# A change to a kernel

A Trainium2 kernel in Tile. Each change is traced through the code before it is run; then its result is given, and at the end why.

## The inputs

From the reference program:

~~~python
D_MODEL = 1024
BATCH = 1
SEQ = 512
DEPTH = 2
DEC_BATCH = 8
DEC_SEQ = 4
PAST_LEN = 4096
PAGE_SIZE = 128
N_META = 16
S5_WIDTH = 768
S5_GROUP = 16
S5_GROUPS = S5_WIDTH // S5_GROUP
S5_STATE = 64
LRU_WIDTH = 768
LRU_BLOCK = 64
LRU_BLOCKS = LRU_WIDTH // LRU_BLOCK
LRU_CONV = 4
LRU_C = 8.0
RET_HEADS = 8
RET_DK = 64
RET_DV = 128
RET_QK = RET_HEADS * RET_DK
RET_V = RET_HEADS * RET_DV
RET_CHUNK = 128
ROPE_BASE = 10000.0
N_BRANCH = 3
D_FF = 2816
FFN_CONV = 3
EPS = 1e-6
IN_SPLITS = (S5_WIDTH, LRU_WIDTH, LRU_WIDTH, RET_QK, RET_QK, RET_V, RET_V, N_BRANCH * D_MODEL)
D_IN = S5_WIDTH + 2 * LRU_WIDTH + 2 * RET_QK + 2 * RET_V + N_BRANCH * D_MODEL
kernel_name = 'hybrid_s5_rglru_retention_step'
F32 = jnp.float32
~~~

The reference program's inputs, by name, type and shape:

~~~text
x_prompt: float32 [1, 512, 1024]
x_sample: float32 [8, 4, 1024]
state_s5_re: float32 [2, 8, 48, 64]
state_s5_im: float32 [2, 8, 48, 64]
state_lru: float32 [2, 8, 768]
cache_lru_conv: float32 [2, 8, 3, 768]
state_ret: float32 [2, 8, 8, 64, 128]
cache_ffn_conv: float32 [2, 8, 2, 2816]
meta_tokens: float32 [16, 1024]
g_pre_mix: float32 [2, 1024]
g_post_mix: float32 [2, 1024]
g_pre_ffn: float32 [2, 1024]
g_post_ffn: float32 [2, 1024]
w_in: float32 [2, 1024, 8448]
s5_a_re: float32 [2, 48, 64]
s5_a_im: float32 [2, 48, 64]
s5_log_step: float32 [2, 48]
s5_b_re: float32 [2, 48, 64, 16]
s5_b_im: float32 [2, 48, 64, 16]
s5_c_re: float32 [2, 48, 16, 64]
s5_c_im: float32 [2, 48, 16, 64]
s5_d: float32 [2, 768]
s5_w_glu: float32 [2, 768, 768]
s5_b_glu: float32 [2, 768]
lru_conv_w: float32 [2, 4, 768]
lru_conv_b: float32 [2, 768]
lru_w_a: float32 [2, 12, 64, 64]
lru_b_a: float32 [2, 768]
lru_w_x: float32 [2, 12, 64, 64]
lru_b_x: float32 [2, 768]
lru_lam: float32 [2, 768]
ret_norm_g: float32 [2, 1024]
w_branch_a: float32 [2, 768, 1024]
w_branch_b: float32 [2, 768, 1024]
w_branch_c: float32 [2, 1024, 1024]
w_out: float32 [2, 1024, 1024]
ffn_w_up: float32 [2, 1024, 5632]
ffn_conv_w: float32 [2, 3, 2816]
ffn_conv_b: float32 [2, 2816]
ffn_w_down: float32 [2, 2816, 1024]
~~~

## The kernel

This version passes the check below. Parts that the changes do not touch are left out, as marked.

~~~python
import math
from contextlib import ExitStack
import numpy as np
import concourse.bass as bass
import concourse.tile as tile
from concourse import mybir
from concourse._compat import with_exitstack
FT = mybir.dt.float32
FR = mybir.dt.float32r
AF = mybir.ActivationFunctionType
OP = mybir.AluOpType
PSUM = bass.MemoryType.PSUM
DRAM = bass.MemoryType.DRAM
DEPTH = 2
D = 1024
NT = 560
NP = 528
H = 280
DFF = 2816
NF = 22
EPS = 1e-6
C = 112
MAGIC = 12582912.0
FGRP = (7, 7, 8)
LPH = (1, 1, 2, 2)
NTC = 6
SWAP = 3
ANGLES = (1, 2, 3, 4, 8, 16, 32, 64, 128, 256, 512)
_VEC = [("g_pre_mix", 8), ("g_post_mix", 8), ("g_pre_ffn", 8), ("g_post_ffn", 8), ("s5_d", 24), ("b_glu", 6),
# ... lines 30 to 35 left out
NVEC = _n
_CST = [("ident", 128), ("cos", NT), ("sin", NT), ("causal", C), ("smask", C), ("rowf", 16), ("kdec", 16), ("kds", 64), ("g1", 16), ("g2", 16),
# ... lines 38 to 42 left out
NCST = _n
def _order():
# ... lines 45 to 48 left out
        for _ in range(LPH[hp]):
# ... lines 50 to 59 left out
    o += [("wo", m) for m in range(8)]
    j0 = 0
    for gi, gn in enumerate(FGRP):
        for j in range(j0, j0 + gn):
            o += [("uf", j), ("gf", j)] if j == SWAP else [("gf", j), ("uf", j)]
        o += [("dn", gi * 8 + m) for m in range(8)]
        j0 += gn
    return o
ORDER = _order()
SIX = ("glu", "ba", "bb")
WA_IDX = {c: i for i, c in enumerate(c for c in ORDER if c[0] not in SIX + ("dn",))}
# ... lines 71 to 73 left out
def tile_hybrid_decoder(ctx: ExitStack, tc: tile.TileContext, I, O, cfg=None):
    nc = tc.nc
    cfg = cfg or {}
    depth = cfg.get("depth", DEPTH)
    clk = dict(V=0.0, A=0.0, G=0.0, P=0.0, D=0.0, set=None, used=0.0)
    SETS = {AF.Tanh: (1, 2), AF.Exp: (3, 1), AF.Gelu_apprx_tanh: (2,), AF.Ln: (3,), AF.Sqrt: (4,)}
    class Paced:
        def __init__(self, engine, key):
            self.engine, self.key = engine, key
        def __getattr__(self, name):
            f, key = getattr(self.engine, name), self.key
            def call(out, *a, **k):
                if name == "preload_act_table_set":
                    if clk["set"] != 3:
                        clk["set"] = 3
                        clk["A"] = max(clk["A"], clk["P"]) + 1.3
                        f(out)
                    return
                n = 1
                for d in out.shape[1:]:
                    n *= d
                if key == "P":
                    src = k["rhs"] if name == "matmul" else out
                    clk["P"] += n * (0.42e-3 if src.dtype == FR else 1.7e-3) + 0.005
                elif key == "D":
                    clk["used"] = max(clk["used"], max(clk["P"], clk["V"], clk["A"]) + 2.5)
                else:
                    if key == "A":
                        c = 0.1 + n * 0.83e-3
                        if name == "activation":
                            t = SETS.get(a[1], ())
                            if t and clk["set"] not in t:
                                c += 1.3
                                clk["set"] = t[0]
                    elif key == "V":
                        c = 0.07 + n * (6.4e-3 if name == "reciprocal" else 1.04e-3)
                    else:
                        c = 0.1 + n * (165e-3 if k.get("op") == OP.pow else 1e-3)
                    clk[key] = max(clk[key], clk["P"]) + c
                    clk["used"] = max(clk["used"], clk[key])
                return f(out, *a, **k)
            return call
    V, A, G, P, SP = (Paced(e, k) for e, k in ((nc.vector, "V"), (nc.scalar, "A"), (nc.gpsimd, "G"), (nc.tensor, "P"), (nc.sync, "D")))
    NHL, NRAW = cfg.get("NHL", 4), cfg.get("NRAW", 2)
    NG, NQ, NX = cfg.get("NG", 45), cfg.get("NQ", 10), cfg.get("NX", 3)
    cpool = ctx.enter_context(tc.tile_pool(name="cpool", bufs=1))
    ring = ctx.enter_context(tc.tile_pool(name="ring", bufs=1))
    gen = ctx.enter_context(tc.tile_pool(name="gen", bufs=1))
    dram = ctx.enter_context(tc.tile_pool(name="dram", bufs=1, space=DRAM))
    pm = ctx.enter_context(tc.tile_pool(name="pm", bufs=1, space=PSUM))
    ctx.enter_context(tc.manual_schedule())
    cnt = [0]
    def nm(name):
        cnt[0] += 1
        return f"{name}_{cnt[0]}"
    used = dict(n=8, side=False)
    def slot(name, dt=FT):
        room(1)
        used["n"] += 1
        return gen.tile([128, NT], dt, name=nm(name), tag="s", bufs=NG)
    def drop(n=1):
        used["n"] -= n
    def pad_tile(name):
        return gen.tile([128, 592], FT, name=nm(name), tag="pad", bufs=3)
    def main_ps():
        return pm.tile([128, 512], FT, name=nm("pm"), tag="m", bufs=4)
    def side_ps(tag="x"):
        return pm.tile([128, 512], FT, name=nm("px"), tag=tag, bufs=2)
    def tt(o, a, b, op=OP.mult, e=V):
        e.tensor_tensor(o, a, b, op=op)
    def ts(o, a, s1, op0, s2=None, op1=None):
        if op1 is None:
            V.tensor_scalar(o, a, s1, None, op0=op0)
        else:
            V.tensor_scalar(o, a, s1, s2, op0=op0, op1=op1)
    def stt(o, a, s, b, op0, op1):
        V.scalar_tensor_tensor(o, a, s, b, op0=op0, op1=op1)
    x0 = []
    for k in range(8):
        x0.append(gen.tile([128, NT], FT, name=f"x{k}", tag="s", bufs=NG))
    vec = [cpool.tile([128, NVEC], FT, name=f"vec{l}") for l in range(depth)]
    SP.dma_start(vec[0], I["vec"][0])
    cst = cpool.tile([128, NCST], FT, name="cst")
    def cc(name):
        o, w = CO[name]
        return cst[:, o:o + w]
    def vv(l, name):
        o, w = VO[name]
        return vec[l][:, o:o + w]
# ... lines 163 to 172 left out
    onesm = cpool.tile([128, 128], FT, name="onesm")
    V.memset(onesm, 1.0 / D)
    epsc = cpool.tile([128, 1], FT, name="epsc")
    V.memset(epsc, EPS)
    etile = cpool.tile([128, 24], FT, name="etile")
    V.memset(etile, math.e)
    mhalf = cpool.tile([128, 10], FT, name="mhalf")
# ... lines 180 to 192 left out
    live, liveX = set(), set()
    st = {"raw": 0, "hi": 0, "next": 0, "pool": None, "ahead": 1}
    def issue_raw(upto):
        while st["raw"] <= min(upto, len(chunks) - 1):
            i = st["raw"]
            src = chunks[i][1]
            t = ring.tile([128, 1024], FT, name=f"wr{i}", tag="raw", bufs=NRAW)
            SP.dma_start(t[:, :src.shape[-1]], src)
            raws[i] = t
            st["raw"] += 1
    def late():
        while lates:
            lates.pop(0)()
    def free_pairs():
        return NHL - len(live) + (NX - len(liveX) if st["pool"] is not None else 0)
    def issue_hi():
        i = st["hi"]
        late()
        issue_raw(i)
        n = chunks[i][1].shape[-1]
        if st["pool"] is not None and len(liveX) < NX:
            liveX.add(i)
            pool, b, x = st["pool"], NX, "x"
        else:
            live.add(i)
            pool, b, x = ring, NHL, ""
        hi = pool.tile([128, 1024], FR, name=f"wh{i}", tag="hi" + x, bufs=b)
        lo = pool.tile([128, 1024], FR, name=f"wl{i}", tag="lo" + x, bufs=b)
        r = raws.pop(i)
        A.copy(hi[:, :n], r[:, :n])
        def lo_part():
            V.tensor_tensor(lo[:, :n], r[:, :n], hi[:, :n].bitcast(FT), op=OP.subtract)
            issue_raw(i + NRAW)
        lates.append(lo_part)
        convs[i] = (hi, lo)
        st["hi"] += 1
    def prefetch():
        while free_pairs() > 0 and st["hi"] < min(len(chunks), st["next"] + st["ahead"]):
            issue_hi()
    def weights(tag):
        i = st["next"]
        assert chunks[i][0][0] == tag, (chunks[i][0], tag)
        st["next"] += 1
        prefetch()
        assert i in convs, (i, live)
        if st["hi"] == i + 1:
            late()
        return i, convs[i]
    def release(i):
        live.discard(i)
        liveX.discard(i)
        convs.pop(i)
    side = []
    SLACK, DEEP, SHALLOW = cfg.get("slack", 0.6), cfg.get("deep", 6.0), cfg.get("shallow", 6.0)
    def start(g, low=False):
        s = [g, clk["P"], low, 0]
        side.append(s)
        return s
    def step(s):
        clk["used"] = clk["P"]
        used["side"] = True
        if cfg.get("verbose") == 2:
            print("step", s[0].__name__, "chunk", st["next"], "P %.1f V %.1f A %.1f ready %.1f" % (clk["P"], clk["V"], clk["A"], s[1]), "used", used["n"])
        try:
            s[3] = next(s[0]) or 0
        except StopIteration:
            side.remove(s)
            return
        finally:
            used["side"] = False
        s[1] = clk["used"] + SLACK
    def pump():
        for s in sorted(side, key=lambda s: s[2]):
            if (s in side and s[1] <= clk["P"] and used["n"] + s[3] <= NG
                    and max(clk["V"], clk["A"]) - clk["P"] < (SHALLOW if s[2] else DEEP)):
                step(s)
    def force(but=None):
        for s in sorted(side, key=lambda s: (s[2], s[1])):
            if s is not but and used["n"] + s[3] <= NG:
                step(s)
                return
        assert False, ("no room", used["n"])
    def room(n):
        while used["n"] + n > NG:
            assert not used["side"]
            force()
    def finish(s, what=""):
        if cfg.get("verbose"):
            print("finish", what, s in side, "chunk", st["next"], "t", clk["P"], clk["V"], clk["A"], used["n"], flush=True)
        while s in side:
            clk["P"] = max(clk["P"], s[1])
            if used["n"] + s[3] > NG:
                force(s)
            else:
                step(s)
    pend = []
    def flush(keep=0):
        while len(pend) > keep:
            pend.pop(0)()
    def split(src, hi, lo, sl, scale=None):
        if scale is None:
            A.copy(hi[:, sl], src[:, sl])
            V.tensor_tensor(lo[:, sl], src[:, sl], hi[:, sl].bitcast(FT), op=OP.subtract)
        else:
            A.activation(hi[:, sl], src[:, sl], AF.Copy, scale=scale)
            V.scalar_tensor_tensor(lo[:, sl], src[:, sl], scale, hi[:, sl].bitcast(FT), op0=OP.mult, op1=OP.subtract)
    HS = [slice(0, H), slice(H, NT)]
    ALL = slice(0, NT)
    def wd(h):
        return HS[h].stop - HS[h].start
    def both():
        return slice(HS[0].start, NT)
    def half(w, rhs, h, evac):
        whi, wlo = w
        n = len(rhs)
        ps = main_ps()[:, :wd(h)]
        for k, (xh, xl) in enumerate(rhs):
            ws = slice(k * 128, k * 128 + 128)
            P.matmul(ps, lhsT=whi[:, ws], rhs=xh[:, HS[h]], start=k == 0, stop=False)
            P.matmul(ps, lhsT=whi[:, ws], rhs=xl[:, HS[h]], start=False, stop=False)
            P.matmul(ps, lhsT=wlo[:, ws], rhs=xh[:, HS[h]], start=False, stop=k == n - 1)
            if k == (n - 1) // 2 and n > 2:
                flush()
                pump()
# ... lines 317 to 320 left out
    def unit(tag, rhs, evac, done=None):
        i, w = weights(tag)
        for h in range(2):
            half(w, rhs, h, evac)
        release(i)
        if done is not None:
            pend.append(done)
    def halves_apart(units, between):
        held = []
# ... lines 330 to 335 left out
        for i, w, rhs, evac, done in held:
            half(w, rhs(), 1, evac)
            release(i)
            prefetch()
            if done is not None:
                pend.append(done)
    def in_turn(units):
        for tag, rhs, evac, done in units:
            unit(tag, rhs(), evac, done)
    def log_exp():
        A.preload_act_table_set("natural_log_exp_and_others")
    def rstd(acc, h, r, by=None):
        s, n = HS[h], wd(h)
        r = r[:, s]
        ps = side_ps()[:, :n]
        P.matmul(ps, lhsT=onesm, rhs=acc[:, s], start=True, stop=True)
        yield 1
        t = slot("rt")[:, :n]
        if by is not None:
            tt(ps, ps, by[:, s])
            tt(ps, ps, by[:, s])
# ... lines 357 to 361 left out
        stt(r, t, -3.0, r, OP.add, OP.mult)
        if by is not None:
            tt(r, r, by[:, s])
        drop()
    def sq_of(src, h, ps=None):
        q = slot("sq")
        A.activation(q[:, :wd(h)], src[:, HS[h]] if ps is None else ps, AF.Square)
        return q
    def acc_sq(acc, q, h, first):
        s = HS[h]
        if first:
            V.tensor_copy(acc[:, s], q[:, :wd(h)])
        else:
            tt(acc[:, s], acc[:, s], q[:, :wd(h)], OP.add)
        drop()
    def scaled_split(x, k, hs, g, h):
        s = HS[h]
        if hs[k] is None:
            hs[k] = (slot("hh", FR), slot("hl", FR))
        A.activation(hs[k][0][:, s], x[:, s], AF.Copy, scale=g[:, k:k + 1])
        stt(hs[k][1][:, s], x[:, s], g[:, k:k + 1], hs[k][0][:, s].bitcast(FT), OP.mult, OP.subtract)
    def chain(N, h, src, f, g, sums, by, dst):
        s, n = HS[h], wd(h)
        yield 5
# ... lines 386 to 419 left out
    def until(N, what, h):
        while N[what] < h:
            c = next(c for c in N["gens"] if c in side)
            clk["P"] = max(clk["P"], c[1])
            if used["n"] + c[3] > NG:
                force(c)
            else:
                step(c)
    def norm_of(hs, g):
        return dict(hs=hs, g=g, sums=slot("sums"), r=slot("rn"), split=-1, ready=-1, gens=[])
    def by_column(N, h, out, ps, cols=None):
        until(N, "ready", h)
        tt(out, ps, N["r"][:, HS[h]] if cols is None else cols(N["r"][:, HS[h]]))
    def s5_prep(l, p):
        def t24(name, n=24):
            return cpool.tile([128, n], FT, name=f"{name}{l}", tag=name)
# ... lines 436 to 516 left out
        tt(t1, nr, li)
        tt(ci, ci, t1, OP.subtract)
        tt(ci, ci, den)
        yield 0
# ... lines 521 to 524 left out
        tt(v3(t2), v3(bim), b3(ci))
        tt(bbr, bbr, t2[:, :384], OP.subtract)
        yield 0
        tt(v3(bbi), v3(bim), b3(cr))
# ... lines 529 to 532 left out
        def table(name, n, bases):
# ... lines 534 to 539 left out
            for j in bases:
                m = min(w, n - w)
                br, bi = (x[:, j * 24:j * 24 + 24, None].to_broadcast([128, 24, m]) for x in (cs, sn))
                u3 = u[:, :24 * m].rearrange("p (a m) -> p a m", m=m)
                tt(r3[:, :, w:w + m], r3[:, :, 0:m], br)
                tt(u3, i3[:, :, 0:m], bi)
                tt(r3[:, :, w:w + m], r3[:, :, w:w + m], u3, OP.subtract)
                tt(i3[:, :, w:w + m], i3[:, :, 0:m], br)
                tt(u3, r3[:, :, 0:m], bi)
# ... lines 549 to 551 left out
            p[name] = (r3, i3)
        yield from table("tB", 16, (3, 4, 5, 6))
        yield from table("tA", 9, (7, 8, 9, 10))
        hn, t8 = t24("hn", 384), t2
        w3 = lambda a, j: a[:, j * 192:j * 192 + 192].rearrange("p (a s) -> p a s", s=8)
        a4r, a4i = (x[:, 72:96, None].to_broadcast([128, 24, 8]) for x in (ar, ai))
        tt(w3(hn, 0), w3(h0, 0), a4r)
        tt(w3(t8, 0), w3(h0, 1), a4i)
        tt(hn[:, 0:192], hn[:, 0:192], t8[:, 0:192], OP.subtract)
        tt(w3(hn, 1), w3(h0, 0), a4i)
        tt(w3(t8, 0), w3(h0, 1), a4r)
# ... lines 563 to 568 left out
    def s5_gen(l, sp, p, ud, zd, qt):
        X = {}
        Bk = [sp.tile([128, 256], FT, name=nm("Bk")) for j in range(2)]
        CA = [[sp.tile([128, 320], FT, name=nm("CA")) for j in range(2)] for i in range(2)]
        Dt = [sp.tile([128, 256], FT, name=nm("Dt")) for i in range(2)]
        for t in Bk + CA[0] + CA[1] + Dt:
            G.memset(t, 0.0)
        def build_T(n):
            a0 = 2 * n
            Ar, Ai = (t[:, a0:a0 + 2, :, None].to_broadcast([128, 2, 9, 16]) for t in p["tA"])
            Br, Bi = (t[:, a0:a0 + 2, None, :].to_broadcast([128, 2, 9, 16]) for t in p["tB"])
            Tc, Ts, u = qt("Tc"), qt("Ts"), qt("Tu")
            f = lambda t: t.rearrange("p (a x y) -> p a x y", a=2, x=9)
            tt(f(Tc), Ar, Br)
            tt(f(u), Ai, Bi)
            tt(Tc, Tc, u, OP.subtract)
            u = qt("Tu")
            tt(f(Ts), Ar, Bi)
            tt(f(u), Ai, Br)
            tt(Ts, Ts, u, OP.add)
            X[n] = dict(T=(Tc, Ts))
        def cmul_bd(dst, j0, nj, src, coef, conj):
            (sr, si), (pr, pi) = src, coef
            w = nj * 32
            t = [qt("cm") for _ in range(4)]
            f = lambda a: a[:, :w].rearrange("p (a j i) -> p a j i", a=2, i=16)
            S = lambda a: a[:, :, None, :].to_broadcast([128, 2, nj, 16])
            K = lambda a: a[:, :, :, None].to_broadcast([128, 2, nj, 16])
            tt(f(t[0]), S(sr), K(pr))
            tt(f(t[1]), S(si), K(pi))
            tt(f(t[2]), S(sr), K(pi))
            tt(f(t[3]), S(si), K(pr))
            for g in range(2):
                s = slice(64 * g, 64 * g + 64)
                d = lambda a: a.rearrange("p (a j g i) -> p a j g i", a=2, g=2, i=16)[s, :, j0:j0 + nj, g, :]
                if conj:
                    tt(d(dst[0]), f(t[0])[s], f(t[1])[s], OP.add)
                    tt(d(dst[1]), f(t[3])[s], f(t[2])[s], OP.subtract)
                else:
                    tt(d(dst[0]), f(t[0])[s], f(t[1])[s], OP.subtract)
                    tt(d(dst[1]), f(t[2])[s], f(t[3])[s], OP.add)
        def pair16(t, n):
            return t[:, 32 * n:32 * n + 32].rearrange("p (a i) -> p a i", i=16)
        def put_bd(dst, j0, src):
            for j in range(2):
                for g in range(2):
                    s = slice(64 * g, 64 * g + 64)
                    A.copy(dst[j].rearrange("p (a j g i) -> p a j g i", a=2, g=2, i=16)[s, :, j0, g, :], src[j][s])
        def build_B(n):
            a0 = 2 * n
            bb = [pair16(t, n) for t in p["bb"]]
            put_bd(Bk, 3, bb)
            br = [qt("br") for _ in range(2)]
            for j in range(2):
                f = lambda t: t[:, :256].rearrange("p (a k x) -> p a k x", a=2, k=4)
                A.copy(f(br[j]), f(Bk[j])[:, :, 3, None, :].to_broadcast([128, 2, 4, 32]))
            X[n]["br"] = br
            rev = [x.rearrange("p (j a) -> p a j", a=24)[:, a0:a0 + 2, 2::-1] for x in (p["ar"], p["ai"])]
            cmul_bd(Bk, 0, 3, bb, rev, False)
        def build_C(n):
            a0 = 2 * n
            c2 = [pair16(t, n) for t in p["c"]]
            put_bd(CA[n % 2], 0, c2)
            co = [x.rearrange("p (j a) -> p a j", a=24)[:, a0:a0 + 2, :] for x in (p["ar"], p["ai"])]
            cmul_bd(CA[n % 2], 1, 4, c2, co, True)
        def pe_W(n):
            ca = CA[n % 2]
            pt, pk = side_ps("z"), side_ps("z")
            for j in range(2):
                for a in range(2):
                    o = (j * 2 + a) * 128
                    P.transpose(pt[:, o:o + 128], Bk[j][:, a * 128:a * 128 + 128], ident)
            for a in range(2):
                for j in range(2):
                    P.matmul(pk[:, a * 128:a * 128 + 128], lhsT=X[n]["br"][j][:, a * 128:a * 128 + 128],
                             rhs=ca[j][:, a * 160:a * 160 + 128], start=j == 0, stop=j == 1)
            X[n]["pW"] = (pt, pk)
        def evac_W(n):
            pt, pk = X[n].pop("pW")
            W1 = [qt("W1") for _ in range(2)]
            A.copy(W1[0][:, :256], pt[:, 0:256])
            A.copy(W1[1][:, :256], pt[:, 256:512])
            d = Dt[n % 2].rearrange("p (a x) -> p a x", a=2)
            k3 = pk[:, :256].rearrange("p (a x) -> p a x", a=2)
            for k in range(4):
                s = slice(32 * k, 32 * k + 32)
                A.copy(d[s, :, 32 * k:128], k3[s, :, 0:128 - 32 * k])
            X[n]["W1"] = W1
        def load_V(m):
            v3 = slot("V").rearrange("p (a c) -> p a c", c=140)
            for k in range(4):
                SP.dma_start(v3[32 * k:32 * k + 32], ud[m].rearrange("(a q) k c -> k q a c", q=32)[k])
            X["V", m] = v3
        def V2(n, a):
            return X["V", n // 2][:, (n % 2) * 2 + a, :]
        k3 = lambda t: t[:, :282].rearrange("p (a c) -> p a c", a=2)
        g3 = lambda t: t[:, :264].rearrange("p (a c) -> p a c", a=2)
        f3 = lambda t: t[:, :280].rearrange("p (a c) -> p a c", a=2)
        def pe_Y(n):
            py = side_ps("z")
            hr, hi = X[n]["H"]
            ca, d = CA[n % 2], Dt[n % 2]
            for a in range(2):
                o = py[:, a * 140:a * 140 + 140]
                P.matmul(o, lhsT=ca[0][:, a * 160 + 32:a * 160 + 160], rhs=k3(hr)[:, a, 0:140], start=True, stop=False)
                P.matmul(o, lhsT=ca[1][:, a * 160 + 32:a * 160 + 160], rhs=k3(hi)[:, a, 0:140], start=False, stop=False)
                P.matmul(o, lhsT=d[:, a * 128:a * 128 + 128], rhs=V2(n, a), start=False, stop=True)
            X[n]["py"] = py
        def evac_Y(n):
            py = X[n]["py"]
            z = qt("z")
            for a in range(2):
                stt(z[:, a * 140:a * 140 + 140], V2(n, a), vv(l, "s5_d")[:, 2 * n + a:2 * n + a + 1],
                    py[:, a * 140:a * 140 + 140], OP.mult, OP.add)
            A.activation(z[:, :280], z[:, :280], AF.Gelu_apprx_tanh)
            X[n]["z"] = z
        def put_z(n):
            SP.dma_start(zd[n // 2][:, (n % 2) * 2:(n % 2) * 2 + 2, :], f3(X[n]["z"]))
            X.pop(n)
            if n % 2:
                X.pop(("V", n // 2))
                drop()
        yield 1
        load_V(0)
        build_T(0)
        yield 0
        build_B(0)
        yield 0
        build_C(0)
        yield 0
        pe_W(0)
        yield 0
        evac_W(0)
        t0 = clk["P"]
        for n in range(12):
            while clk["P"] < t0 + n * cfg.get("pace", 0):
                yield 0
            yield 0
            m, x = n // 2, X[n]
            a0 = 2 * n
            psr, psi = side_ps("z"), side_ps("z")
            for ps, w in ((psr, x["W1"][0]), (psi, x["W1"][1])):
                for a in range(2):
                    P.matmul(ps[:, a * 140:a * 140 + 140], lhsT=w[:, a * 128:a * 128 + 128], rhs=V2(n, a), start=True, stop=True)
            x.pop("W1")
            yield 0
            Tc, Ts = (t.rearrange("p (a c) -> p a c", a=2)[:, :, 0:132] for t in x["T"])
            Sr, Si = f3(psr)[:, :, 8:140], f3(psi)[:, :, 8:140]
            t1, t2, t3, t4 = (qt("r") for _ in range(4))
            tt(g3(t1), Sr, Tc)
            tt(g3(t4), Sr, Ts)
            tt(g3(t2), Si, Ts)
            tt(g3(t3), Si, Tc)
            hn = p["hn"]
            for j, ps in enumerate((psr, psi)):
                o = hn[:, j * 192 + a0 * 8:j * 192 + a0 * 8 + 16].rearrange("p (a s) -> p a s", s=8)
                tt(o, o, f3(ps)[:, :, 0:8], OP.add)
            yield 0
            tt(t1[:, :264], t1[:, :264], t2[:, :264], OP.add)
            tt(t3[:, :264], t3[:, :264], t4[:, :264], OP.subtract)
            yield 0
            zr, zi = t2, t4
            for a in range(2):
                e4 = p["E"][:, 72 + a0 + a:73 + a0 + a].to_broadcast([128, 132])
                for z, q in ((zr, t1), (zi, t3)):
                    V.tensor_tensor_scan(z[:, a * 132:a * 132 + 132], e4, q[:, a * 132:a * 132 + 132], 0.0, op0=OP.mult, op1=OP.add)
            hr, hi = qt("Hr"), qt("Hi")
            x["H"] = (hr, hi)
            for j, t in enumerate((hr, hi)):
                G.memset(k3(t)[:, :, 8:9], 0.0)
                A.copy(k3(t)[:, :, 0:8], p["h0"][:, j * 192 + a0 * 8:j * 192 + a0 * 8 + 16].rearrange("p (a s) -> p a s", s=8))
            if n:
                pe_Y(n - 1)
            yield 1
            if n % 2 == 0 and m + 1 < 6:
                load_V(m + 1)
            tt(g3(t1), g3(zr), Tc)
            tt(g3(t3), g3(zi), Ts)
            tt(k3(hr)[:, :, 9:141], g3(t1), g3(t3), OP.subtract)
            yield 0
            tt(g3(t1), g3(zr), Ts)
            tt(g3(t3), g3(zi), Tc)
            tt(k3(hi)[:, :, 9:141], g3(t1), g3(t3), OP.add)
            for j, t in enumerate((hr, hi)):
                A.copy(p["fin"][:, j * 24 + a0:j * 24 + a0 + 2], k3(t)[:, :, 140])
            if n:
                yield 0
                evac_Y(n - 1)
                yield 0
                put_z(n - 1)
            if n + 1 < 12:
                yield 0
                build_T(n + 1)
                yield 0
                build_B(n + 1)
                yield 0
                build_C(n + 1)
                yield 0
                pe_W(n + 1)
                yield 0
                evac_W(n + 1)
        yield 0
        pe_Y(11)
        yield 0
        evac_Y(11)
        yield 0
        put_z(11)
        SP.dma_start(O["s5p"][l], p["fin"])
        SP.dma_start(O["s5s"][l], p["hn"])
    def lru_prep(l, q):
        def t6(name, n=6):
            return cpool.tile([128, n], FT, name=f"{name}{l}", tag=name)
# ... lines 781 to 784 left out
        e, s, z, r, m = t6("le"), t6("lls"), t6("lz"), t6("lrr"), t6("lm")
        stt(e, lam, -1.0, lam, OP.mult, OP.max)
        ts(e, e, -1.0, OP.mult)
        G.tensor_tensor(e, etile[:, :6], e, op=OP.pow)
# ... lines 789 to 798 left out
        stt(r, r, 1.0, s, OP.add, OP.mult)
        ts(m, lam, -1.0, OP.mult, 0.0, OP.max)
        stt(r, r, 2.0, m, OP.mult, OP.add)
        sp2, ha, hx = t6("sp2"), t6("ha"), t6("hx")
# ... lines 803 to 809 left out
    def lru_gen(l, q, j, xp, X, before):
        raw = ring.tile([128, 256], FT, name=nm("lwr"), tag="lwr", bufs=1)
# ... lines 812 to 826 left out
        yield 2
        while before is not None and not before["gated"]:
            yield 2
        hi = ring.tile([128, 256], FR, name=nm("lwh"), tag="lwh", bufs=1)
        lo = ring.tile([128, 256], FR, name=nm("lwl"), tag="lwl", bufs=1)
        A.copy(hi, raw)
        xh, xl = slot("xch", FR), slot("xcl", FR)
        V.tensor_copy(xh, xc)
        tt(xl, xc, xh.bitcast(FT), OP.subtract)
        tt(lo, raw, hi.bitcast(FT), OP.subtract)
        yield 2
        tr, ti = slot("ltr"), slot("lti")
        for t, wo, b in ((tr, 0, q["ha"]), (ti, 128, q["hx"])):
            pss = [main_ps()[:, :H] for _ in range(2)]
            for h, ps in enumerate(pss):
                s = slice(h * H, h * H + H)
                P.matmul(ps, lhsT=hi[:, wo:wo + 128], rhs=xh[:, s], start=True, stop=False)
                P.matmul(ps, lhsT=hi[:, wo:wo + 128], rhs=xl[:, s], start=False, stop=False)
                P.matmul(ps, lhsT=lo[:, wo:wo + 128], rhs=xh[:, s], start=False, stop=True)
            def evac(t=t, b=b, pss=pss):
                for h, ps in enumerate(pss):
                    A.activation(t[:, h * H:h * H + H], ps, AF.Tanh, bias=b[:, j:j + 1], scale=0.5)
                X["evac"] = X.get("evac", 0) + 1
            pend.append(evac)
            n = X.get("evac", 0)
            yield 0
            while X.get("evac", 0) == n:
                yield 0
        X["gated"] = True
        drop(2)
        sp2, sm2 = q["sp2"][:, j:j + 1], q["sm4"][:, j:j + 1]
# ... lines 858 to 894 left out
    def ret_gen(l, hp, T, ycd, rp, before):
        kf, qf = T["k"], T["q"]
        hs = slice(2 * hp, 2 * hp + 2)
        def swapped(t):
            s = slot("rs")
            for a, b in ((0, 32), (32, 0), (64, 96), (96, 64)):
                SP.dma_start(s[a:a + 32], t[b:b + 32])
            return s
        def vs(c, h):
            return T["v"][c // 2][:C, (c % 2) * 256 + h * 128:(c % 2) * 256 + h * 128 + 128]
# ... lines 905 to 916 left out
        while before is not None and before in side:
# ... lines 918 to 969 left out
        S = rp["S"]
# ... lines 971 to 981 left out
        of = []
        def outs(c, po):
            M = C if c < 4 else 80
# ... lines 985 to 996 left out
        def stats(c0, n, po):
            of.append(slot("of"))
            A.copy(of[-1][:C, :n * 256], po[:C, :n * 256])
            for i in range(2 * n):
                V.bn_stats(bn[:C, (c0 * 2 + i) * 6:(c0 * 2 + i) * 6 + 6], po[:C, i * 128:i * 128 + 128])
# ... lines 1002 to 1072 left out
    xmid = dram.tile([128, 8, NT], FT, name="xmid")
    xnext = dram.tile([128, 8, NT], FT, name="xnext")
    def strided_evac(dst4, ps, h, op=A.copy):
        if h == 0:
            op(dst4[:, :, 8:78], ps, lambda a: a.rearrange("p (c k) -> p k c", k=4))
        else:
            op(dst4[:, :, 78:140], ps, lambda a: a[:, :248].rearrange("p (c k) -> p k c", k=4))
            op(dst4[:, :, 0:8], ps, lambda a: a[:, 248:280].rearrange("p (c k) -> p k c", k=4))
    def pad_evac(t, ps, h, hist, N):
        w = hist + 4
        s = HS[h]
        if h == 0:
            by_column(N, h, t[:, hist + s.start:hist + s.stop], ps)
        else:
            n = NP - s.start
            by_column(N, h, t[:, hist + s.start:hist + NP], ps[:, :n], lambda a: a[:, :n])
            v = lambda a: a[:, n:].rearrange("p (s t) -> p s t", t=4)
            by_column(N, h, t[:, hist + NP:hist + NP + 8 * w].rearrange("p (s t) -> p s t", t=w)[:, :, hist:], v(ps), v)
# ... lines 1091 to 1094 left out
            def ev(h, ps, box=box):
                if "t" not in box:
                    box["t"] = slot("u").rearrange("p (k c) -> p k c", k=4)
                strided_evac(box["t"], ps, h, lambda o, ps, f: by_column(N, h, o, f(ps), f))
            def done(box=box, m=m):
                def put():
                    yield 0
                    SP.dma_start(ud[m], box.pop("t"))
                    drop()
                puts.append(start(put()))
            us.append(("u", lambda: N["hs"], ev, done))
        return us
    def k_or_q(T, n, hs):
        def ev(h, ps):
            if n not in T:
                T[n] = slot(n + "f")
            A.copy(T[n][:, HS[h]], ps)
        return (n, lambda: hs, ev, None)
# ... lines 1113 to 1115 left out
        def then():
            until(N, "split", 1)
            between()
            st["pool"] = None
            st["ahead"] = NHL + NX
# ... lines 1121 to 1131 left out
    udd = [[dram.tile([128, 4, 140], FT, name=f"ud{l}_{m}") for m in range(6)] for l in range(depth)]
    TT = [dict() for _ in range(depth)]
    preps = []
    def start_preps(l, low):
        preps[:] = [start(s5_prep(l, pp[l]), low), start(lru_prep(l, qq[l]), low)]
# ... lines 1137 to 1150 left out
    with ExitStack() as ph:
        st["pool"] = ph.enter_context(tc.tile_pool(name="boot", bufs=1))
        N = norm_of([None] * 8, vv(0, "g_pre_mix"))
# ... lines 1154 to 1164 left out
        def u0_between():
            drop(8)
            SP.dma_start(cst, I["cst"])
            for l in range(1, depth):
                SP.dma_start(vec[l], I["vec"][l])
                ts(vec[l][:, 0:32], vec[l][:, 0:32], -0.5, OP.mult)
            start_preps(0, False)
        first_units(N, udd[0], TT[0], u0_between)
        x0 = None
    for l in range(depth):
# ... lines 1175 to 1177 left out
        with ExitStack() as ph:
            sp = ph.enter_context(tc.tile_pool(name=f"s5p{l}", bufs=1))
            def hslot(name):
                return sp.tile([128, 288], FT, name=nm(name), tag="q", bufs=NQ)
            zd = [dram.tile([128, 4, 140], FT, name=f"zd{l}_{m}") for m in range(6)]
            yd = [dram.tile([128, NT], FT, name=f"yd{l}_{m}") for m in range(6)]
            ycd = [dram.tile([128, NT], FT, name=f"ycd{l}_{m}") for m in range(8)]
            def s5_all():
                while preps[0] in side or any(u in side for u in puts):
                    yield 0
                yield from s5_gen(l, sp, p, udd[l], zd, hslot)
            s5 = start(s5_all(), True)
            rp = dict(qd=sp.tile([128, 64], FT, name=f"qd{l}"), qm=[sp.tile([128, 448], FT, name=f"qm{l}{h}") for h in range(2)],
                      kd4=sp.tile([128, 128], FT, name=f"kd4{l}"), k4=sp.tile([128, 128], FT, name=f"k4{l}"),
                      fin=sp.tile([128, 128], FT, name=f"fin{l}"),
                      S=[sp.tile([128, 256], FT, name=f"S{l}{c}") for c in range(4)],
                      bn=sp.tile([128, 60], FT, name=f"bn{l}"), mv=sp.tile([128, 20], FT, name=f"mv{l}"),
                      rn=sp.tile([128, 10], FT, name=f"rn{l}"), nb=sp.tile([128, 10], FT, name=f"nb{l}"))
# ... lines 1196 to 1203 left out
            rtok = sp.tile([128, 5], FT, name=f"rtok{l}")
# ... lines 1205 to 1207 left out
            def lru_units(j):
# ... lines 1209 to 1214 left out
                X = dict(yd=yd[j], gated=False)
                bef = lx[-1][0] if lx else None
                def go():
                    X["gen"] = start(lru_gen(l, q, j, xp, X, bef))
                unit("xb", hs, lambda h, ps: pad_evac(xp, ps, h, 3, N), go)
                def ev(h, ps):
                    if h == 0:
                        X["g"] = slot("gb")
                    by_column(N, h, ps, ps)
                    A.activation(X["g"][:, HS[h]], ps, AF.Gelu_apprx_tanh)
# ... lines 1225 to 1227 left out
            for hp in range(4):
                T = TT[l] if hp == 0 else {}
# ... lines 1230 to 1249 left out
                            def ev(ps=ps, c0=c0, c1=c, T=T):
                                T["v"].append(slot("v"))
                                for i in range(c1 - c0 + 1):
                                    A.activation(T["v"][-1][:C, i * 256:i * 256 + 256], ps[:C, i * 256:i * 256 + 256], AF.Copy,
                                                 scale=rtok[:C, c0 + i:c0 + i + 1])
# ... lines 1255 to 1262 left out
                    def ev(h, ps, box=box):
                        if h == 0:
                            box["t"] = slot("sg")
                        t = box["t"][:, HS[h]]
                        by_column(N, h, ps, ps)
                        A.activation(t, ps, AF.Tanh, scale=0.5)
                        stt(t, t, 1.0, ps, OP.add, OP.mult)
# ... lines 1270 to 1275 left out
                def ev(h, ps):
                    if "t" not in box:
                        box["t"] = new("tg")
                    t = box["t"]
                    by_column(N, h, ps, ps)
                    if n == "ta":
                        strided_evac(t.rearrange("p (k c) -> p k c", k=4), ps, h,
                                     lambda o, ps, f: A.activation(o, f(ps), AF.Tanh, scale=0.5))
                    else:
                        A.activation(t[:, HS[h]], ps, AF.Tanh, scale=0.5)
                unit(n, hs, ev)
                return box
            def load_split(srcs, out, scale=None):
                for src in srcs:
                    yield 3
                    t = slot("y")
                    SP.dma_start(t, src)
                    yield 2
                    a, b = slot("yh", FR), slot("yl", FR)
                    split(t, a, b, ALL, scale)
                    drop()
                    out.append((a, b))
# ... lines 1298 to 1305 left out
                def ev(h, ps, m=m):
                    t = mt[m] = box[m]["t"]
                    stt(t[:, HS[h]], t[:, HS[h]], 1.0, ps, OP.add, OP.mult)
# ... lines 1309 to 1322 left out
                def ev(h, ps, m=m, box=box):
                    stt(ps, box["t"][:, HS[h]], 1.0, ps, OP.add, OP.mult)
                    tt(mt[m][:, HS[h]], mt[m][:, HS[h]], ps, OP.add)
# ... lines 1326 to 1331 left out
        with ExitStack() as ph:
            glp = ph.enter_context(tc.tile_pool(name=f"glu{l}", bufs=1))
            def gslot(name, dt=FT):
                return glp.tile([128, NT], dt, name=nm(name), tag="g", bufs=13)
# ... lines 1336 to 1342 left out
            def split_z():
                for t in zt:
                    yield 2
                    a, b = slot("zh", FR), slot("zl", FR)
                    split(t, a, b, ALL)
                    zh.append((a, b))
# ... lines 1349 to 1352 left out
                def ev(h, ps, m=m):
                    A.activation(ps, ps, AF.Tanh, bias=p["hg"][:, m:m + 1], scale=0.5)
                    stt(zt[m][:, HS[h]], ps, 1.0, zt[m][:, HS[h]], OP.add, OP.mult)
# ... lines 1356 to 1366 left out
            def split_m(i):
                a, b = slot("mh", FR), slot("ml", FR)
                split(mt[i], a, b, ALL, 0.5)
                drop()
                mh[i] = (a, b)
            for m in range(8):
                def ev(h, ps, m=m):
                    stt(ps, ta[m]["t"][:, HS[h]], 1.0, ps, OP.add, OP.mult)
                    for lo, hi, c0, c1 in ((0, NP, 8, 140), (NP, NT, 0, 8)):
                        uv = mt[m][:, lo:hi].rearrange("p (c k) -> p k c", k=4)[:, 2 * h:2 * h + 2, :]
                        tt(uv, uv, ps.rearrange("p (k c) -> p k c", k=2)[:, :, c0:c1], OP.add)
                def done(m=m):
                    if m < 2:
                        drop()
                    split_m(m)
# ... lines 1382 to 1390 left out
        with ExitStack() as ph:
            st["pool"] = fp = ph.enter_context(tc.tile_pool(name=f"ffn{l}", bufs=1))
# ... lines 1393 to 1402 left out
            def out_unit(m):
                def ev(h, ps):
                    if ft[m] is None:
                        ft[m] = slot("fo")
                    A.copy(ft[m][:, HS[h]], ps)
                    acc_sq(acc, sq_of(None, h, ps), h, m == 0)
                return ("wo", lambda: mh, ev, None)
# ... lines 1410 to 1413 left out
            def put_mid(t, k, h):
                SP.dma_start(xmid[:, k, HS[h]], t[:, HS[h]])
            def put_next(t, k, h):
                SP.dma_start(xnext[:, k, HS[h]], t[:, HS[h]])
            def put_y(t, k, h):
                a, b = max(HS[h].start, 16), HS[h].stop
                SP.dma_start(O["y"][:, k * (NT - 16) + a - 16:k * (NT - 16) + b - 16], t[:, a:b])
            N = M = norm_of(mh, vv(l, "g_pre_ffn"))
            def mid(h):
                N["gens"].append(start(chain(M, h, xsrc, ft, gpo, acc, None, put_mid)))
# ... lines 1424 to 1428 left out
            ch = fp.tile([128, 44 * 8], FT, name=f"fch{l}")
            SP.dma_start(ch, I["ffnc"][l])
            oc = fp.tile([128, 22 * 18], FT, name=f"foc{l}")
# ... lines 1432 to 1449 left out
            def up_units(j, apart):
                B = {}
                def ev_g(h, ps):
                    if h == 0:
                        gp = B["gp"] = pad_tile("gp")
                        V.memset(gp[:, c0:c0 + 2], 0.0)
                        A.copy(gp[:, 530:578].rearrange("p (s t) -> p s t", t=6)[:, :, 0:2],
                               ch[:, j * 16:j * 16 + 16].rearrange("p (s t) -> p s t", t=2))
                    pad_evac(B["gp"], ps, h, 2, M)
                def put(src, sl):
                    tt(B["t"][:, sl], B["t"][:, sl], src)
                    split(B["t"], *fh[j], sl)
                def both_in():
                    fh[j] = (slot("fh", FR), slot("fl", FR))
                    put(B["u"][:, both()], both())
                    drop(2)
                def done_g():
                    t = slot("ga")
                    conv_act(j, B.pop("gp"), t)
                    B["t"] = t
                    if B.get("full"):
                        both_in()
                def ev_u(h, ps):
                    if apart:
                        if h == 0:
                            B["u"] = slot("uf")
                        A.copy(B["u"][:, HS[h]], ps)
                        return
                    if h == 0:
                        fh[j] = (slot("fh", FR), slot("fl", FR))
                    put(ps, HS[h])
                def done_u():
                    if not apart:
                        drop()
                    elif "t" in B:
                        both_in()
                    else:
                        B["full"] = True
# ... lines 1488 to 1491 left out
            def up_between():
                until(M, "split", 1)
                drop(9)
            halves_apart(ups[:nah], up_between)
            nxt = nah
            for gi, gn in enumerate(FGRP):
# ... lines 1498 to 1508 left out
                def dn_unit(m):
                    def ev(h, ps, gi=gi, final=final):
                        s = HS[h]
                        if gi == 0:
                            if h == 0:
                                part[m] = slot("part")
                            A.copy(part[m][:, s], ps)
                        else:
                            tt(part[m][:, s], part[m][:, s], ps, OP.add)
                        if final:
                            acc_sq(facc, sq_of(part[m], h), h, m == 0)
                    return ("dn", lambda r=rhs_d: r, ev, None)
# ... lines 1521 to 1528 left out
                N = None if last else norm_of(rhs_d, vv(l + 1, "g_pre_mix"))
                def end(h):
                    g = start(chain(N, h, xmid, part, gpf, facc, M["r"], put_y if last else put_next))
                    if not last:
                        N["gens"].append(g)
                    return g
# ... lines 1535 to 1541 left out
                    def end_between():
                        drop(10)
                        start_preps(l + 1, True)
                    first_units(N, udd[l + 1], TT[l + 1], end_between)
def _pack(inp):
# ... lines 1547 to 1552 left out
    def tiles(W, cols):
        K = W.shape[0] // 128
        return W[:, cols].reshape(K, 128, -1).transpose(1, 0, 2).reshape(128, -1)
# ... lines 1556 to 1561 left out
    for l in range(DEPTH):
        cs = lambda o, m: slice(o + m * 128, o + m * 128 + 128)
        W = g("w_in")[l]
# ... lines 1565 to 1586 left out
        put("s5_d", np.tile(g("s5_d")[l].reshape(24, 32).T, (4, 1)))
# ... lines 1588 to 1614 left out
    pos = np.concatenate([np.arange(NP), np.tile(4096 + np.arange(4), 8)]).astype(f)
    inv = (10000.0 ** (-np.arange(32) / 32.0)).astype(f)
    ang = (pos[None, :] * inv[:, None]).astype(f).astype(np.float64)
    put("cos", np.tile(np.cos(ang), (4, 1)).astype(f))
# ... lines 1619 to 1665 left out
_OUT = {"y": (128, 8 * (NT - 16)), "s5p": (DEPTH, 128, 48), "s5s": (DEPTH, 128, 384), "lruh": (DEPTH, 128, 54), "lruc": (DEPTH, 128, 162),
        "retp": (DEPTH, 4, 128, 128), "rets": (DEPTH, 8, 128, 512), "ffnc": (DEPTH, 128, 396)}
def _unpack(r):
    c = np.ascontiguousarray
    y = r["y"].reshape(128, 8, NT - 16).transpose(2, 1, 0).reshape(NT - 16, D)
    s5p = r["s5p"].reshape(DEPTH, 2, 64, 2, 24).transpose(3, 0, 4, 1, 2).reshape(2, DEPTH, 1, 48, 64)
    s5s = r["s5s"].reshape(DEPTH, 2, 64, 2, 24, 8).transpose(3, 0, 5, 4, 1, 2).reshape(2, DEPTH, 8, 48, 64)
    lh = r["lruh"].reshape(DEPTH, 128, 6, 9).transpose(0, 3, 2, 1).reshape(DEPTH, 9, 768)
    lc = r["lruc"].reshape(DEPTH, 128, 6, 9, 3).transpose(0, 3, 4, 2, 1).reshape(DEPTH, 9, 3, 768)
    rp = r["retp"].reshape(DEPTH, 1, 8, 64, 128)
    rs = r["rets"].reshape(DEPTH, 8, 2, 64, 4, 128).transpose(0, 4, 2, 1, 3, 5).reshape(DEPTH, 8, 8, 64, 128)
    fc = r["ffnc"].reshape(DEPTH, 128, 22, 9, 2).transpose(0, 3, 4, 2, 1).reshape(DEPTH, 9, 2, DFF)
    return (c(y[None, :NP - 16]), c(y[NP - 16:].reshape(8, 4, D)), c(s5p[0]), c(s5p[1]), c(lh[:, :1]), c(lc[:, :1]), c(rp), c(fc[:, :1]),
            c(s5s[0]), c(s5s[1]), c(lh[:, 1:]), c(lc[:, 1:]), c(rs), c(fc[:, 1:]))
def kernel(**inputs):
    import concourse.bacc as _bacc
    from concourse.bass_utils import run_bass_kernel_spmd as _run
    nc = _bacc.Bacc("TRN2", target_bir_lowering=False, num_devices=1)
    arrays = _pack(inputs)
    I = {k: nc.dram_tensor(f"in_{k}", a.shape, FT, kind="ExternalInput").ap() for k, a in arrays.items()}
    O = {k: nc.dram_tensor(f"out_{k}", s, FT, kind="ExternalOutput").ap() for k, s in _OUT.items()}
    with tile.TileContext(nc) as tc:
        tile_hybrid_decoder(tc, I, O)
    r = _run(nc, [{f"in_{k}": a for k, a in arrays.items()}], core_ids=[0])
    return _unpack({k: np.asarray(r.results[0][f"out_{k}"]) for k in _OUT})
~~~

## The check

Each version is built for the chip and then run in the instruction-level simulator with its race detector on. The run must end, and the outputs must be finite and agree with the reference within bounds. A version can fail by a data race, a semaphore race, a deadlock, NaN or inf, wrong values, a read of memory that it has not written, or a refusal by the build. The simulator fills memory that was never written with NaN and refuses most reads of bytes that still belong to an earlier tile. Tile gives a tile its slot at its first write; tiles of one tag take their slots in the order in which the code first writes them, while other ready work may be reordered; a deadlock over slots is found when the kernel is built.

## Change 1, to the kernel above

~~~diff
--- before.py
+++ after.py
@@ -280,11 +280,12 @@
         if cfg.get("verbose"):
             print("finish", what, s in side, "chunk", st["next"], "t", clk["P"], clk["V"], clk["A"], used["n"], flush=True)
         while s in side:
-            clk["P"] = max(clk["P"], s[1])
-            if used["n"] + s[3] > NG:
-                force(s)
+            t = min((t for t in side if t is s or t[2] and s[2]), key=lambda t: t[1])
+            clk["P"] = max(clk["P"], t[1])
+            if used["n"] + t[3] > NG:
+                force(t)
             else:
-                step(s)
+                step(t)
     pend = []
     def flush(keep=0):
         while len(pend) > keep:
@@ -586,27 +587,21 @@
             tt(f(Ts), Ar, Bi)
             tt(f(u), Ai, Br)
             tt(Ts, Ts, u, OP.add)
-            X[n] = dict(T=(Tc, Ts))
+            X[n]["T"] = (Tc, Ts)
         def cmul_bd(dst, j0, nj, src, coef, conj):
             (sr, si), (pr, pi) = src, coef
             w = nj * 32
-            t = [qt("cm") for _ in range(4)]
+            t = [qt("cm") for _ in range(2)]
             f = lambda a: a[:, :w].rearrange("p (a j i) -> p a j i", a=2, i=16)
             S = lambda a: a[:, :, None, :].to_broadcast([128, 2, nj, 16])
             K = lambda a: a[:, :, :, None].to_broadcast([128, 2, nj, 16])
-            tt(f(t[0]), S(sr), K(pr))
-            tt(f(t[1]), S(si), K(pi))
-            tt(f(t[2]), S(sr), K(pi))
-            tt(f(t[3]), S(si), K(pr))
-            for g in range(2):
-                s = slice(64 * g, 64 * g + 64)
-                d = lambda a: a.rearrange("p (a j g i) -> p a j g i", a=2, g=2, i=16)[s, :, j0:j0 + nj, g, :]
-                if conj:
-                    tt(d(dst[0]), f(t[0])[s], f(t[1])[s], OP.add)
-                    tt(d(dst[1]), f(t[3])[s], f(t[2])[s], OP.subtract)
-                else:
-                    tt(d(dst[0]), f(t[0])[s], f(t[1])[s], OP.subtract)
-                    tt(d(dst[1]), f(t[2])[s], f(t[3])[s], OP.add)
+            for j in range(2):
+                tt(f(t[0]), S((sr, si)[j]), K(pr))
+                tt(f(t[1]), S((si, sr)[j]), K(pi))
+                for g in range(2):
+                    s = slice(64 * g, 64 * g + 64)
+                    d = dst[j].rearrange("p (a j g i) -> p a j g i", a=2, g=2, i=16)[s, :, j0:j0 + nj, g, :]
+                    tt(d, f(t[0])[s], f(t[1])[s], OP.add if conj == (j == 0) else OP.subtract)
         def pair16(t, n):
             return t[:, 32 * n:32 * n + 32].rearrange("p (a i) -> p a i", i=16)
         def put_bd(dst, j0, src):
@@ -688,23 +683,41 @@
             if n % 2:
                 X.pop(("V", n // 2))
                 drop()
+        zb = dict(n=0, Y=-1, N=0)
+        def bank(n):
+            while zb["n"] + n > 2:
+                yield 0
+            zb["n"] += n
+        def ahead():
+            for n in range(12):
+                while n > zb["N"] + 1:
+                    yield 0
+                X[n] = {}
+                yield 0
+                build_B(n)
+                while zb["Y"] < n - 2:
+                    yield 0
+                yield 0
+                build_C(n)
+                yield 0
+                yield from bank(2)
+                pe_W(n)
+                yield 0
+                evac_W(n)
+                zb["n"] -= 2
+                yield 0
+                build_T(n)
+                X[n]["ready"] = True
+        st5 = start(ahead(), True)
         yield 1
         load_V(0)
-        build_T(0)
-        yield 0
-        build_B(0)
-        yield 0
-        build_C(0)
-        yield 0
-        pe_W(0)
-        yield 0
-        evac_W(0)
-        t0 = clk["P"]
         for n in range(12):
-            while clk["P"] < t0 + n * cfg.get("pace", 0):
+            yield 0
+            while "ready" not in X.get(n, ()):
                 yield 0
-            yield 0
+            yield from bank(2)
             m, x = n // 2, X[n]
+            zb["N"] = n
             a0 = 2 * n
             psr, psi = side_ps("z"), side_ps("z")
             for ps, w in ((psr, x["W1"][0]), (psi, x["W1"][1])):
@@ -723,7 +736,12 @@
             for j, ps in enumerate((psr, psi)):
                 o = hn[:, j * 192 + a0 * 8:j * 192 + a0 * 8 + 16].rearrange("p (a s) -> p a s", s=8)
                 tt(o, o, f3(ps)[:, :, 0:8], OP.add)
+            zb["n"] -= 2
             yield 0
+            if n:
+                yield from bank(1)
+                pe_Y(n - 1)
+                zb["Y"] = n - 1
             tt(t1[:, :264], t1[:, :264], t2[:, :264], OP.add)
             tt(t3[:, :264], t3[:, :264], t4[:, :264], OP.subtract)
             yield 0
@@ -738,7 +756,9 @@
                 G.memset(k3(t)[:, :, 8:9], 0.0)
                 A.copy(k3(t)[:, :, 0:8], p["h0"][:, j * 192 + a0 * 8:j * 192 + a0 * 8 + 16].rearrange("p (a s) -> p a s", s=8))
             if n:
-                pe_Y(n - 1)
+                evac_Y(n - 1)
+                zb["n"] -= 1
+                put_z(n - 1)
             yield 1
             if n % 2 == 0 and m + 1 < 6:
                 load_V(m + 1)
@@ -751,22 +771,6 @@
             tt(k3(hi)[:, :, 9:141], g3(t1), g3(t3), OP.add)
             for j, t in enumerate((hr, hi)):
                 A.copy(p["fin"][:, j * 24 + a0:j * 24 + a0 + 2], k3(t)[:, :, 140])
-            if n:
-                yield 0
-                evac_Y(n - 1)
-                yield 0
-                put_z(n - 1)
-            if n + 1 < 12:
-                yield 0
-                build_T(n + 1)
-                yield 0
-                build_B(n + 1)
-                yield 0
-                build_C(n + 1)
-                yield 0
-                pe_W(n + 1)
-                yield 0
-                evac_W(n + 1)
         yield 0
         pe_Y(11)
         yield 0
~~~

### Trace

1. Hunks in order.
 - `finish`: picks the earliest of `s` and the other low generators, and steps that one.
 - `build_T`: stores `T` in an existing `X[n]`.
 - `cmul_bd`: two `cm` tiles (tag `q`) in place of four, used for j = 0 and then j = 1.
 - `bank`/`zb`: a count over the two PSUM buffers of tag `z`.
 - `ahead`: a second low generator running build_B, build_C, pe_W, evac_W and build_T for group n, up to one group in front of the main loop.
 - Main loop: waits for `ready`; `pe_Y(n-1)` moves before the scans; `evac_Y`/`put_z` move into the step that writes `Hr`/`Hi`; the serial build at the loop's end goes. `NQ` stays 10.

2. Does the halved `cmul_bd` keep its values? j=0: t0=sr·pr, t1=si·pi; j=1: t0=sr... in fact `(sr, si)[1]`=si, so t0=si·pr, and t1=sr·pi. The formulas use `K(pr)` for t0 and `K(pi)` for t1. With conj, j=0 adds and j=1 gives si·pr−sr·pi, matching the old t3−t2. Without conj, `conj == (j == 0)` is False for j=0 (subtract) and True for j=1 (add). Both match the removed code. The second pass rewrites t0 after its readers, in V order with tracked WAR. Closed.

3. Does `finish` hang at trace level? For low `s` it also steps `ahead`, on which `s5` waits. For a non-low `s` the filter leaves only `s`. `ahead` yields 0 and allocates no `s` slot, so `s[3]` is 0. After `X[11]["ready"] = True` the loop ends in the same step, so `ahead` leaves `side` before main runs n=11. Closed.

4. Do `X`, `CA`, `Dt` and `Bk` stay consistent? build_C(2) writes `CA[0]` only after `zb["Y"]` is 0, set once pe_Y(0) is emitted in main n=1. evac_W(2) on `Dt[0]` follows. build_B(n+1) on `Bk` comes after pe_W(n) in the same generator. build_C(1) needs Y ≥ −1, true at once. put_z(n−1) pops an `X` entry whose last use is past. Closed by `while zb["Y"] < n - 2`.

5. PSUM tag `z`, two buffers. psr/psi take 2 and give them back after the `hn` adds. pe_Y takes 1 until evac_Y; pe_W takes 2 until evac_W. The last pe_Y(11) runs after `ahead` ended and main's counts are returned. No more than two live in trace order. Can the waits form a loop? ahead(n+1) cannot reach pe_W before pe_Y(n−1) for n ≥ 1, and with pe_Y's count of 1 outstanding it waits for main's next step, which needs no bank. Closed by `while zb["n"] + n > 2`.

6. Tag `q`, ten slots. First the old code, to calibrate. At t1..t4: T 2, H(n−1) 2, W1 already read, t 4 = 8, then Hr/Hi = 10 before pe_Y(n−1). build_B(n+1): H 2, T 2, br 2, cm 4 = 10. The old order therefore fits 10 exactly, counted in trace order.

7. New code, main n=0. Step a sets `zb["N"] = 0`, which lets `ahead` pass `while n > zb["N"] + 1` for group 1. Both generators sit in `side` as low, and `pump` steps each one as its `s[1]` is reached, so they roughly alternate:
 - b: t1..t4. Live T(0) 2 + t 4 = 6.
 - ahead: build_B(1): br 2 + cm 2 = 10; cm ends, leaving 8.
 - c: adds into t1, t3.
 - d: scans, Hr/Hi: T 2, t 4, br 2, H 2 = 10. br stays live until pe_W(1).
 - ahead: build_C(1): its two `cm` make 12.
 The holders: T(0) and t1..t4 are last read in the two main steps after d (`tt(g3(t1), g3(zr), Tc)` and so on); H(0) at pe_Y(0) in main n=1; br at pe_W(1), which reads the `CA` that this build_C writes. All the releases come later than the first write of `cm`.

8. Can anything free a slot at that point? The writes of `cm` are V instructions, and the reads that would free T and t are V instructions emitted behind them. br needs pe_W(1), behind build_C. H(0) needs its own V writes. If V keeps the emitted order, V waits on a slot that only V's later instructions release: a cycle. If Tile lifts the ready H arithmetic past the blocked `cm`, T and t1..t4 come free and the loop closes.

9. Which holds here? The kernel enters `tc.manual_schedule()`, and its emission order comes from its own clock model. It counts `s` slots, weight pairs and now `z` banks strictly in trace order (`room`, `free_pairs`, `bank`), all of which points to kept order. The Trainium skill gives VectorE a strict FIFO queue, so at run time nothing there overtakes either. `q` has no such count, and `NQ` did not grow.

10. Middle trip, n=1: step b gives T 2 + H(0) 2 + t 4 = 8, plus br(2) 2 = 10, and cm waits for pe_Y(0), emitted on PE in step c; that closes through another engine. Step d: T 2, t 4, br 2, H(1) 2 = 10, then `z` is the eleventh, written by a V `stt` ahead of the V reads that free T and t. The same shape recurs. At n=11 there is no further `ahead`: T 2, t 4, H(11) 2, z 1 = 9, which fits.

11. Could `ahead` lag enough to avoid every overlap? Main's steps b to f carry V work and so set `s[1]` past V's clock, and `yield 1` after d may also hold main for room, while `ahead` has no such hold. Over eleven groups an overlap is close to unavoidable.

12. Other operands: `d` slices, `to_broadcast` and engines are those of the removed lines; no new PSUM access from G or DMA. Closed.

13. Weighing: arithmetic, buffer parity and PSUM counts hold. The `q` tag asks for 11 to 12 live tiles of 10, with the release behind the waiting instruction on V. The forecast is a slot deadlock found at the build; the doubt left is whether the builder reorders V's ready work.

Verdict before the run: it deadlocks (chance of passing: 27 in 100).

### Result

The version deadlocked.

~~~text
DeadlockException: Deadlock detected!
Tile wr26_2356 (needed by I-2357, InstDMACopy from kernel.py::114) is waiting for a slot of tag 'raw' of pool 'ring' (bufs=2); all of that tag's slots are held by wr24_2145, wr25_2260.
Tile Tu_202_2272 (needed by I-2274, InstTensorTensor from kernel.py::114) is waiting for a slot of tag 'q' of pool 's5p0' (bufs=10); all of that tag's slots are held by Hi_190_2182, Hr_189_2181, Tc_160_1928, Tc_199_2266, Ts_161_1929, Ts_200_2267, r_170_1984, r_171_1985, r_172_1986, r_173_1987.
Tile px_214_2380 (needed by I-2382, InstMatmult from kernel.py::114) is waiting for a slot of tag 'x' of pool 'pm' (bufs=2); all of that tag's slots are held by px_204_2307, px_205_2308.
If the tiles on a line above must be live at the same time, raise bufs= for their tag or give some of them another tag.
  line 1691, in kernel: with tile.TileContext(nc) as tc:
~~~

## Trying a fix

Steps 7, 8 and 13 find it; here `Tu_202` of `build_T(1)`, not `cm`, is eleventh: T(0) 2, `r` 4, H(0) 2, T(1) 2. VectorE's later reads free them; other lines follow. The repair tried here is to bound `q` in emission order, without assuming SBUF room for larger `NQ`.

~~~diff
--- before.py
+++ after.py
@@ -707,4 +707,6 @@
                 zb["n"] -= 2
                 yield 0
+                while zb["Y"] < n - 1:
+                    yield 0
                 build_T(n)
                 X[n]["ready"] = True
@@ -739,8 +741,4 @@
             zb["n"] -= 2
             yield 0
-            if n:
-                yield from bank(1)
-                pe_Y(n - 1)
-                zb["Y"] = n - 1
             tt(t1[:, :264], t1[:, :264], t2[:, :264], OP.add)
             tt(t3[:, :264], t3[:, :264], t4[:, :264], OP.subtract)
@@ -751,4 +749,12 @@
                 for z, q in ((zr, t1), (zi, t3)):
                     V.tensor_tensor_scan(z[:, a * 132:a * 132 + 132], e4, q[:, a * 132:a * 132 + 132], 0.0, op0=OP.mult, op1=OP.add)
+            yield 1
+            if n % 2 == 0 and m + 1 < 6:
+                load_V(m + 1)
+            tt(g3(t1), g3(zr), Tc)
+            tt(g3(t3), g3(zi), Ts)
+            tt(g3(t2), g3(zr), Ts)
+            tt(g3(t4), g3(zi), Tc)
+            yield 0
             hr, hi = qt("Hr"), qt("Hi")
             x["H"] = (hr, hi)
@@ -756,26 +762,17 @@
                 G.memset(k3(t)[:, :, 8:9], 0.0)
                 A.copy(k3(t)[:, :, 0:8], p["h0"][:, j * 192 + a0 * 8:j * 192 + a0 * 8 + 16].rearrange("p (a s) -> p a s", s=8))
-            if n:
-                evac_Y(n - 1)
-                zb["n"] -= 1
-                put_z(n - 1)
-            yield 1
-            if n % 2 == 0 and m + 1 < 6:
-                load_V(m + 1)
-            tt(g3(t1), g3(zr), Tc)
-            tt(g3(t3), g3(zi), Ts)
             tt(k3(hr)[:, :, 9:141], g3(t1), g3(t3), OP.subtract)
-            yield 0
-            tt(g3(t1), g3(zr), Ts)
-            tt(g3(t3), g3(zi), Tc)
-            tt(k3(hi)[:, :, 9:141], g3(t1), g3(t3), OP.add)
+            tt(k3(hi)[:, :, 9:141], g3(t2), g3(t4), OP.add)
             for j, t in enumerate((hr, hi)):
                 A.copy(p["fin"][:, j * 24 + a0:j * 24 + a0 + 2], k3(t)[:, :, 140])
-        yield 0
-        pe_Y(11)
-        yield 0
-        evac_Y(11)
-        yield 0
-        put_z(11)
+            yield 0
+            yield from bank(1)
+            pe_Y(n)
+            zb["Y"] = n
+            yield 0
+            evac_Y(n)
+            zb["n"] -= 1
+            yield 0
+            put_z(n)
         SP.dma_start(O["s5p"][l], p["fin"])
         SP.dma_start(O["s5s"][l], p["hn"])
~~~

Emission order now bounds `q`. The main loop holds at most 6: T with t1..t4, then t1..t4 with H. Beside it `ahead` holds at most br and cm, 4, so 10 in all. `build_T` waits for `pe_Y(n - 1)`, when main holds at most 3 and `ahead` 5. The in-place products keep their values, and no bank wait sits inside the t phase. New risks are a changed pump order and a hidden shortage in another tag. Chance of passing: 77 in 100.

The patched version passed the check.

The run confirms that `q` fits ten slots and that no other tag was short; it was not run on a chip. The patch cures the fault, in emission order. It gives up two things: the next group's `build_T` beside main's `t1`..`t4`, and the putting off of `pe_Y(n - 1)`, `evac_Y` and `put_z` into the next trip. `NQ` has no slack. That the blocked tables belong to group 1 is inferred; the message prints no group. VectorE's later reads do not free all ten holders: H(0) is freed by the matmuls of `pe_Y(0)` and the copies into `fin`, which wait for VectorE's writes of `Hr` and `Hi`. That the `raw` line follows can be read from `lo_part`, whose subtraction runs on VectorE; for the `x` line it is inferred, since lines of the users of that tag are left out. No hunk was tested alone.

## Why change 1 failed

The rule that decides the case: a tag's live tiles, summed in emitted order, must fit its slots when the reads that free them stand behind the waiting write on the same in-order engine, or wait for work that does. The code's `manual_schedule()` and the message both point to kept order.

With both `W1` tiles still live, emitted order asks for 13. The message shows no `W1` among the holders: their readers are the matmuls of the next trip on TensorE, which do not stand behind the waiting write. The ten holders and the waiter make 11. Before the change, `build_T(n + 1)` followed main's last reads of the products and tables in the same generator, which protected it.

On a chip. The build stops while the instructions are being ordered, so no program exists and nothing reaches a chip.

The trace in hindsight. Steps 7 to 9 decided it: live `T`, `t1`..`t4` and `H`, their release behind the waiting V instruction, and V order kept.

Step 7: "its two `cm` make 12" is a possible path, but the reported waiter is `Tu_202`, and no `br` is among the holders.

Step 7: "Step a sets `zb["N"] = 0`, which lets `ahead` pass" is false. `zb = dict(n=0, Y=-1, N=0)` already admits group 1.

Step 13: "11 to 12 live tiles of 10" agrees with the eleventh tile of the message, but it is not the peak. It leaves out `build_T` of the next group, where the count in emitted order, with the two `W1` tiles, is 13.

The result settles the doubt over reordering in steps 8 and 13: nothing lifted the later reads past I-2274.

To carry over. When a serial build is split into a generator that runs ahead, sum every live tile of the shared tag at each interleaving, including outputs waiting for the consumer such as `W1`. Then check whether the releasing reads stand behind the waiting write on the same in-order engine, or depend on work that does; a read on another engine that depends on none of it can still free its slot.
